# A change to a kernel

A Trainium2 kernel in raw Bass. Each change is traced through the code before it is run; then its result is given, and at the end why.

## The inputs

From the reference program:

~~~python
D_MODEL = 1024
BATCH = 1
SEQ = 512
DEPTH = 1
DEC_BATCH = 1
DEC_SEQ = 512
PAST_LEN = 128
GRID_W = 64
N_MIXERS = 3
EPS = 1e-6
NA_HEADS = 16
NA_HEAD_DIM = D_MODEL // NA_HEADS
NA_MAX_KH = 8
NA_KW = 16
POOL_WINDOWS = (2, 4, 8, 16)
POOL_GROUPS = 4
POOL_GROUP_DIM = D_MODEL // POOL_GROUPS
GLA_HEADS = 4
GLA_DK = D_MODEL // 2
GLA_DV = D_MODEL
GLA_HEAD_K = GLA_DK // GLA_HEADS
GLA_HEAD_V = GLA_DV // GLA_HEADS
GLA_GATE_RANK = 16
GLA_GATE_TAU = 16.0
GLA_CHUNK = 64
GLA_IN_WIDTH = 2 * GLA_DK + 2 * GLA_DV + 2 * GLA_GATE_RANK
N_EXPERTS = 16
EC_CAPACITY = 2
D_EXPERT = 2048
kernel_name = 'hybrid_bidir_encoder_na_pool_gla_ec'
_drawn_inputs = setup_inputs
def setup_inputs(seed: int = 0) -> dict:
    key = jax.random.key(seed)
    ks = jax.random.split(key, 24)
    n_a, n_b, n_c = _mixer_counts()
    nrm = jax.random.normal
    f32 = jnp.float32
    return {
        'x_prompt': nrm(ks[0], (BATCH, SEQ, D_MODEL), f32),
        'x_sample': nrm(ks[1], (DEC_BATCH, DEC_SEQ, D_MODEL), f32),
        'norm_mix_g': 1.0 + 0.02 * nrm(ks[2], (DEPTH, D_MODEL), f32),
        'norm_ffn_g': 1.0 + 0.02 * nrm(ks[3], (DEPTH, D_MODEL), f32),
        'final_norm_g': 1.0 + 0.02 * nrm(ks[4], (D_MODEL,), f32),
        'na_w_qkv': nrm(ks[5], (n_a, D_MODEL, 3 * D_MODEL), f32) * D_MODEL ** -0.5,
        'na_rpb': 0.02 * nrm(ks[6], (n_a, NA_HEADS, 2 * NA_MAX_KH - 1, 2 * NA_KW - 1), f32),
        'na_w_o': nrm(ks[7], (n_a, D_MODEL, D_MODEL), f32) * D_MODEL ** -0.5,
        'pool_w': nrm(ks[8], (n_b, POOL_GROUPS, POOL_GROUP_DIM, POOL_GROUP_DIM), f32) * POOL_GROUP_DIM ** -0.5,
        'pool_scale': 1.0 + 0.02 * nrm(ks[9], (n_b, D_MODEL), f32),
        'gla_w_in': nrm(ks[10], (n_c, D_MODEL, GLA_IN_WIDTH), f32) * D_MODEL ** -0.5,
        'gla_w_gate_f': nrm(ks[11], (n_c, GLA_GATE_RANK, GLA_DK), f32) * GLA_GATE_RANK ** -0.5,
        'gla_b_gate_f': 0.1 * nrm(ks[12], (n_c, GLA_DK), f32),
        'gla_w_gate_b': nrm(ks[13], (n_c, GLA_GATE_RANK, GLA_DK), f32) * GLA_GATE_RANK ** -0.5,
        'gla_b_gate_b': 0.1 * nrm(ks[14], (n_c, GLA_DK), f32),
        'gla_norm_g': 1.0 + 0.02 * nrm(ks[15], (n_c, GLA_DV), f32),
        'gla_w_o': nrm(ks[16], (n_c, GLA_DV, D_MODEL), f32) * GLA_DV ** -0.5,
        'router_w': nrm(ks[17], (DEPTH, D_MODEL, N_EXPERTS), f32) * D_MODEL ** -0.5,
        'moe_w_gate': nrm(ks[18], (DEPTH, N_EXPERTS, D_MODEL, D_EXPERT), f32) * D_MODEL ** -0.5,
        'moe_w_up': nrm(ks[19], (DEPTH, N_EXPERTS, D_MODEL, D_EXPERT), f32) * D_MODEL ** -0.5,
        'moe_w_down': nrm(ks[20], (DEPTH, N_EXPERTS, D_EXPERT, D_MODEL), f32) * D_EXPERT ** -0.5,
    }
def setup_inputs(seed=0):
    import zlib
    import numpy as np
    out = dict(_drawn_inputs(seed))
    spreads = {}
    factors = {'norm_mix_g': 5.91, 'norm_ffn_g': 3.479, 'final_norm_g': 2.87, 'na_rpb': 7.863}
    for name, (base, spread) in spreads.items():
        noise = np.random.default_rng([zlib.crc32(name.encode()), seed]).standard_normal(out[name].shape)
        drawn = base * np.exp(spread * noise) if base else spread * noise
        out[name] = __import__('jax').numpy.asarray(drawn.astype(out[name].dtype))
    for name, factor in factors.items():
        out[name] = (out[name] * factor).astype(out[name].dtype)
    return out
~~~

## The kernel

This version passes the check below. Parts that the changes do not touch are left out, as marked.

~~~python
import numpy as np
import concourse.bass as bass
from concourse import mybir
from contextlib import ExitStack
F32 = mybir.dt.float32
F32R = mybir.dt.float32r
U32 = mybir.dt.uint32
ALU = mybir.AluOpType
ACT = mybir.ActivationFunctionType
AX = mybir.AxisListType
P = 128
D = 1024
T = 512
TRUNKS = 2
GRID_W = 64
ROWS = T // GRID_W
KW = 16
KH = 8
HEADS = 16
HD = D // HEADS
E = 16
CAP = 2 * T // E
F = 2048
EPS = 1e-6
MASKED = -1e30
KC = D // P
TILES = T // P
QCOLS = GRID_W // TILES
WIN = 2 * P
WIN_COL = [min(max(QCOLS * i - KW // 2, 0), GRID_W - WIN // ROWS) for i in range(TILES)]
KIND = [0, 1, 1, 2]
PAIRED = 2
HALF_TILES = TILES // 2
GROUP = 4
GROUPS = HEADS // GROUP
GC = GROUP * HD
RAW_SLOTS = 8
SLOTS = 4
PAIR = 2048
HALF = F // 2
BANK = 512
LINE = 512
FRONT_Q = TRUNKS * GROUPS
GU_PAIRS = 8
# ... lines 45 to 55 left out
SLOT = {"pre": dict(q=0, k=1), "first": dict(v=2, q=3, k=0), "inner": dict(v=1, w=2, q=3, k=0), "last": dict(v=1, w=2, o=3)}
FRONT_PAIRS = TRUNKS * len(PAIRS)
ROUTER_BANKS = (2, 6)
NORM_BANKS = (2, 3, 6, 7)
FIRST_BANKS = (5, 2, 3, 6, 7, 4, 0, 1)
# ... lines 61 to 66 stand in the diff
    if g is None:
        return at
    return at + pre + {"first": 0, "inner": first + (g - 1) * inner, "last": first + (GROUPS - 2) * inner}[stage_name(g)]
def turn(b, g, job):
    jobs = STAGES["pre" if g is None else stage_name(g)]
    at = [n for n, _ in jobs].index(job)
    bank = jobs[at][1]
# ... lines 74 to 78 left out
HT_AFTER = 6
QUARTER = 32
# ... lines 81 to 86 stand in the diff
    wqkv_v = w_qkv.rearrange("(k p) n -> p k n", p=P)
    wo_v = w_o.rearrange("(k p) n -> p k n", p=P)
    with ExitStack() as ctx:
        def sb(name, shape, dt=F32):
            return ctx.enter_context(nc.sbuf_tensor(name, shape, dt))
        def sem(name):
            return ctx.enter_context(nc.semaphore(name))
        ident = sb("ident", [P, P])
        rw = sb("rw", [P, KC, QUARTER])
        adder = sb("adder", [P, E])
        aff = sb("aff", [P, TILES, 2, TRUNKS * E])
# ... lines 98 to 110 left out
        topv = sb("topv", [LISTS, CAP])
        topi = sb("topi", [LISTS, CAP], U32)
        topt_all = sb("topt", [P, 3, CAP], U32)
        gv_all = sb("gv", [P, 2, CAP])
        gi = sb("gi", [LISTS, 2, CAP])
        topt, gv = topt_all[0:LISTS, :, :], gv_all[0:LISTS, :, :]
        pick = topt_all[:, :, 0:TRUNKS * E].bitcast(F32)
        lows = topt_all[:, 0:2, TRUNKS * E:CAP].bitcast(F32)
# ... lines 119 to 124 stand in the diff
            ut_high = front.enter_context(nc.sbuf_tensor("ut_high", [P, KC * T], F32R, align_bytes=LINE))
            ut_rest = front.enter_context(nc.sbuf_tensor("ut_rest", [P, KC * T], F32R, align_bytes=LINE))
        xt_high, xt_rest = sb_line("xt_high", [P, D], F32R), sb_line("xt_rest", [P, D], F32R)
# ... lines 128 to 132 left out
        xh = sb_line("xh", [P, TILES, D])
        arena = sb_line("arena", [P, TILES, D])
        early = sb_line("early", [P, TILES * D])
        v = sb_line("v", [P, TILES, GC])
        grow = sb_line("grow", [P, D])
        with ExitStack() as attention:
            v_off = attention.enter_context(nc.sbuf_tensor("v_off", [P, TILES - 1, GC], F32, align_bytes=LINE))
            bias_sb = attention.enter_context(nc.sbuf_tensor("bias_sb", [P, 2, 3, WIN], F32, align_bytes=LINE))
            ot_high = attention.enter_context(nc.sbuf_tensor("ot_high", [P, 2, T], F32R, align_bytes=LINE))
            ot_rest = attention.enter_context(nc.sbuf_tensor("ot_rest", [P, 2, T], F32R, align_bytes=LINE))
# ... lines 143 to 145 left out
        kt = early[:, 2 * T:4 * T].rearrange("p (m t) -> p m t", m=2)
        bias_of = (bias_sb, early[:, 4 * T:4 * T + PAIRED * 3 * WIN].rearrange("p (a c k) -> p a c k", a=PAIRED, c=3))
        scores = [arena[:, r, :].rearrange("p (i k) -> p i k", i=TILES) for r in (3, 0)]
# ... lines 149 to 155 stand in the diff
        silu = xh[:, 1, :]
# ... lines 157 to 161 left out
        ps = ctx.enter_context(nc.psum_tensor("ps", [P, 8 * BANK], F32))
        def bank(b, n=1):
            return ps[:, b * BANK:(b + n) * BANK]
# ... lines 165 to 172 left out
        raw_in = [sem(f"raw_in{j}") for j in range(RAW_SLOTS)]
        voff_in = sem("voff_in")
        h_out = sem("h_out")
        u_out = sem("u_out")
        gathered = sem("gathered")
# ... lines 178 to 182 left out
        high_done = sem("high_done")
        rest_done = sem("rest_done")
        pair_used = sem("pair_used")
# ... lines 186 to 195 left out
        scaled = sem("scaled")
# ... lines 197 to 201 left out
        max_done = sem("max_done")
# ... lines 203 to 216 left out
        lg_step = sem("lg_step")
        lexp_done = sem("lexp_done")
        aff_done = sem("aff_done")
        afft_mm = sem("afft_mm")
        top_step = sem("top_step")
# ... lines 222 to 228 stand in the diff
        last_in = sem("last_in")
# ... lines 230 to 248 left out
        def wait_copied(eng, b, g, job):
            bank, before = turn(b, g, job)
            eng.wait_ge(free[bank], before + 1)
# ... lines 252 to 254 left out
        def head_count(b, g):
            return HEADS * b + GROUP * g
        @block.sync
        def _(sp):
# ... lines 259 to 262 left out
            def gate_up_rows(e, h, jj):
                rows_ = (w_gate, w_up)[jj % 2][bass.ds(e * D + (jj // 2) * 2 * P, 2 * P), h * HALF:(h + 1) * HALF]
                return rows_.rearrange("(k p) n -> p k n", p=P)
            def down_rows(e, h, jj):
                return w_down[bass.ds(e * F + h * HALF + jj * 2 * P, 2 * P), :].rearrange("(k p) n -> p k n", p=P)
            def load_pair(e, i, src):
                sp.wait_ge(rest_done, SLOTS * (body_q(e, i) - RAW_SLOTS // SLOTS) + i % SLOTS + 1)
                r = i % RAW_SLOTS
                sp.dma_start(raws[r].rearrange("p (k n) -> p k n", k=src.shape[1]), src).then_inc(raw_in[r], 16)
            def load_first(i):
                if i < SLOTS:
                    return load(FRONT_Q, i, gate_up_rows(0, 0, i))
                if i < SLOTS + 2:
                    sp.wait_ge(voff_in, 32 * TRUNKS * GROUPS)
                elif i == SLOTS + 2:
# ... lines 278 to 283 stand in the diff
                if n >= FRONT_PAIRS:
                    return load_first(n - FRONT_PAIRS)
                what, g = PAIRS[n % len(PAIRS)]
                if what == "w":
                    src = wo_v[:, 2 * g:2 * g + 2, :]
                else:
                    c = "qkv".index(what) * D + g * GC
                    src = wqkv_v[:, :, c:c + GC]
# ... lines 292 to 317 left out
            for b in range(TRUNKS):
# ... lines 319 to 333 left out
                load_bias(b, GROUPS, 1)
# ... lines 335 to 346 stand in the diff
                for n in (2 * c, 2 * c + 1):
                    i = 2 * (n % 2)
                    sp.dma_start(h_rows[c][:, i:i + 2, :], h_dram[2 * n * P:2 * (n + 1) * P, :].rearrange("(i p) d -> p i d", p=P)).then_inc(h_in[n], 16)
                for jj in (2 * c, 2 * c + 1):
                    load_pair(E - 1, GU_PAIRS + D_PAIRS + jj, down_rows(E - 1, 1, jj))
            for t in range(FIN_TILES):
                sp.wait_ge(fin_done, t + 1)
# ... lines 354 to 357 left out
        def _(pool):
# ... lines 359 to 365 left out
            for b in range(TRUNKS):
                if b:
                    pool.wait_ge(u_out, 32 * b)
                    pool.wait_ge(h_out, 16 * b)
                    pool.dma_start(*rows_of(xh, x, b)).then_inc(xh_in, 16)
                if b + 1 < TRUNKS:
                    pool.wait_ge(s_mm, HEADS * (b + 1))
                    for i in range(TILES):
# ... lines 374 to 379 stand in the diff
                pool.dma_start(src, out).then_inc(h_out, 16)
                pool.wait_ge(grow_in, 16)
                for i in range(TILES):
                    pool.wait_ge(scaled, TILES * b + i + 1)
                    nc.gpsimd.tensor_tensor(arena[:, i, :], arena[:, i, :], grow[:, :], ALU.mult).then_inc(xs_done, 1)
                    if i % 2:
                        pool.wait_ge(xs_done, TILES * b + i + 1)
                        out, src = rows_of(arena, u_dram, b, i - 1, i + 1)
# ... lines 388 to 399 stand in the diff
                    gather(e + 1)
                if e:
                    pool.wait_ge(scattered, 16 * e)
                    pool.sem_inc(ys_free, 1)
                pool.wait_ge(ys_done, e + 2)
                pool.indirect_dma_start(h_dram, bass.IndirectOffsetOnAxis(ap=rows[:, e:e + 1], axis=0), ys, None,
                                        compute_op=ALU.add).then_inc(scattered, 16)
# ... lines 407 to 413 left out
        def _(act):
            def high(q, j):
                act.wait_ge(raw_in[j], 16 * (q + 1))
                nc.scalar.copy(w_high[:, j, :], raw[:, j, :]).then_inc(high_done, 1)
# ... lines 418 to 422 left out
            def root(c):
                act.wait_ge(var_done, c + 2)
                cols = slice(TILES * c, TILES * (c + 1) if c < 3 * TRUNKS else TILES * c + 1)
# ... lines 426 to 448 left out
            def next_high(b, g, what, last_job, q):
                wait_full(act, b, g, last_job)
                high(q, SLOT["pre" if g is None else stage_name(g)][what])
# ... lines 452 to 478 left out
            def scale_h(b):
                act.wait_ge(rstd_done, b + 1)
                act.wait_ge(rt_used, TILES * (b + 1))
                for i in range(TILES):
                    at = TILES * (TRUNKS + b) + i
                    nc.scalar.activation(arena[:, i, :], xh[:, i, :], ACT.Copy, scale=rstd[:, at:at + 1]).then_inc(scaled, 1)
            def exp_logits(b):
                act.wait_ge(lg_step, 3 * (b + 1))
                nc.scalar.activation(lg[:, :, :], lg[:, :, :], ACT.Exp).then_inc(lexp_done, 1)
            def group(b, g):
                A = head_count(b, g)
                kind = stage_name(g)
# ... lines 491 to 503 stand in the diff
                    copy_pt(A, 1)
# ... lines 505 to 523 left out
                else:
# ... lines 525 to 527 left out
                    split_ot(A, g, 0)
# ... lines 529 to 535 stand in the diff
            first_root(0)
# ... lines 537 to 544 left out
            for b in range(TRUNKS):
# ... lines 546 to 556 left out
                for i in range(1, TILES - 1):
# ... lines 558 to 563 stand in the diff
                h_squares(b, TILES - 1)
                root(TRUNKS + b)
                copy_part(b, TILES - 1)
                if b + 1 == TRUNKS:
                    exp_logits(b)
# ... lines 569 to 587 stand in the diff
            def hidden_high(s):
                act.wait_ge(ht_mm, s + 1)
                nc.scalar.copy(ht_high[:, :], bank(6, 2)).then_inc(hth_done, 1)
            def result(e, used_by_down):
                act.wait_ge(pair_used, used_by_down)
                act.wait_ge(ys_free, e + 1)
                nc.scalar.activation(ys, bank(4, 2), ACT.Copy, scale=gate_w[:, bass.ds(e, 1)]).then_inc(ys_done, 1)
# ... lines 595 to 606 stand in the diff
            hidden_high(0)
            act.wait_ge(gate_done, TRUNKS)
# ... lines 609 to 646 left out
        def _(dve):
            def rest(q, j, r=None):
                dve.wait_ge(high_done, SLOTS * q + j + 1)
                nc.vector.tensor_tensor(w_rest[:, j, :], raws[j if r is None else r], w_high[:, j, :].bitcast(F32), ALU.subtract).then_inc(rest_done, 1)
# ... lines 651 to 749 left out
            def split_x(b):
                for kc in range(KC):
                    dve.wait_ge(uth_done, KC * b + kc + 1)
                    k = NORM_BANKS[kc % 4] if b else FIRST_BANKS[kc]
                    nc.vector.scalar_tensor_tensor(out=ut_rest[:, kc * T:(kc + 1) * T], in0=bank(k),
                                                   scalar=g_col[:, kc:kc + 1], in1=ut_high[:, kc * T:(kc + 1) * T].bitcast(F32),
                                                   op0=ALU.mult, op1=ALU.subtract).then_inc(utr_done, 1)
            def before_groups(b):
                copy_k(b, None, 0)
                rest(SLOTS * b + 1, 0)
                copy_k(b, None, 1)
            def group(b, g):
# ... lines 762 to 786 stand in the diff
                    rest(at, SLOT[kind]["v"])
# ... lines 788 to 801 left out
                    rest(at, SLOT[kind]["q"])
# ... lines 803 to 810 stand in the diff
                    biased(A, b, g, 3)
# ... lines 812 to 822 left out
                    if b + 1 < TRUNKS:
                        x_squares(b + 1, 3)
# ... lines 825 to 831 stand in the diff
                    add_out(b, g, "o", 5, 7)
# ... lines 833 to 836 left out
                        x_scale(b + 1, 2, 3)
# ... lines 838 to 843 stand in the diff
            rest(0, 0)
            split_x(0)
            for j in range(1, SLOTS):
                rest(0, j)
            before_groups(0)
# ... lines 849 to 854 stand in the diff
            for b in range(TRUNKS):
# ... lines 856 to 878 left out
                nc.vector.reciprocal(lstat[:, b, 2, :], lstat[:, b, 1, :]).then_inc(aff_done, 1)
                dve.wait_ge(aff_done, 3 * b + 2)
                nc.vector.tensor_tensor(aff[:, :, :, b * E:(b + 1) * E],
                                        lg[:, :, :].rearrange("p i (a n) -> p i a n", a=1).broadcast_to([P, TILES, 2, E]),
                                        lstat[:, b, 2, :].rearrange("p (i a n) -> p i a n", a=1, n=1).broadcast_to([P, TILES, 2, E]),
                                        ALU.mult).then_inc(aff_done, 1)
# ... lines 885 to 943 stand in the diff
                dve.wait_ge(hth_done, s + 1)
                nc.vector.tensor_tensor(ht_rest[:, :], bank(6, 2), ht_high[:, :].bitcast(F32), ALU.subtract).then_inc(htr_done, 1)
# ... lines 946 to 954 stand in the diff
            with dve.Fori(0, E - 1) as e:
                rests(e, AHEAD, HT_AFTER)
# ... lines 957 to 998 left out
        def _(pe):
# ... lines 1000 to 1048 left out
            def score(A, b, g, hh):
# ... lines 1050 to 1058 left out
                for i in range(HALF_TILES):
                    tile = HALF_TILES * half + i
                    lo = WIN_COL[tile] * ROWS
                    for a in range(PAIRED):
                        at, on = (HALF_TILES * a + i) * WIN, slice(a * HD, (a + 1) * HD)
# ... lines 1064 to 1073 left out
            def values(A, b, g, hh):
                p, half = hh // 2, hh % 2
                pe.wait_ge(pt_dve, A + hh + 1)
                pe.wait_ge(pt_act, A + hh + 1)
                if half == 0 and not (isinstance(A, int) and A + hh == 0):
                    pe.wait_ge(ot_done, 2 * (GROUPS * b + g) + p)
                if hh == 0:
# ... lines 1081 to 1086 stand in the diff
                    for c in range(2):
                        for a in range(PAIRED):
                            at, head = (HALF_TILES * a + i) * WIN + c * P, PAIRED * p + a
# ... lines 1090 to 1093 left out
            def group(b, g):
                A = head_count(b, g)
                kind = stage_name(g)
# ... lines 1097 to 1132 left out
                    project_t(b, g, "k1", n + 3)
# ... lines 1134 to 1139 stand in the diff
                    score(A, b, g, 3)
# ... lines 1141 to 1150 left out
                    pe.wait_ge(ot_done, 2 * (GROUPS * b + g + 1))
# ... lines 1152 to 1155 left out
                    turn_h(b, 1)
# ... lines 1157 to 1162 stand in the diff
                    project_out(b, g, "o", 7, 8, n + 2)
# ... lines 1164 to 1169 left out
                    quarter_logits(b, 3)
# ... lines 1171 to 1176 stand in the diff
                    if i >= 2:
                        pe.wait_ge((rt_act, rt_dve)[half], TILES * b + i - 1)
                    for kc in range(half * KC // 2, (half + 1) * KC // 2):
# ... lines 1180 to 1182 left out
            def quarter_logits(b, i):
                pe.wait_ge(rw_done, 3)
                pe.wait_ge(rt_act, TILES * b + i + 1)
                for step in range(KC // QUARTERS):
                    if step:
                        pe.wait_ge(rt_dve, TILES * b + i + 1)
                    for j in range(QUARTERS):
                        kc = QUARTERS * step + j
# ... lines 1191 to 1209 left out
            for i in range(TILES):
                pe.wait_ge(xe_done, i + 1)
                for kc in range(KC):
                    last = nc.tensor.transpose(bank(FIRST_BANKS[kc])[:, i * P:(i + 1) * P], early_t[:, i, kc * P:(kc + 1) * P], ident[:, :])
                    if i == TILES - 1:
                        last.then_inc(xt_front, 1)
# ... lines 1216 to 1237 stand in the diff
                    pe.wait_ge(htr_done, before)
                for kc in range(KC):
                    last = nc.tensor.transpose(bank(6, 2)[:, kc * P:(kc + 1) * P], xg[:, kc * P:(kc + 1) * P], ident[:, :])
                    if kc % (KC // 2) == KC // 2 - 1:
                        last.then_inc(xt_mm, 1)
            def gate_up(s, q_of, first=0, end=GU_PAIRS):
                for i in range(first, end):
                    j = i % SLOTS
                    pe.wait_ge(rest_done, SLOTS * q_of(i) + j + 1)
                    for k in range(2):
                        kc = 2 * (i // 2) + k
                        at = slice(kc * P, (kc + 1) * P)
                        last = products([(bank(2 * (i % 2) + n), xt_high[:, at], xt_rest[:, at], *w(j, k * HALF + n * BANK, BANK),
                                          kc == 0, kc == KC - 1) for n in range(2)])
                    last.then_inc(pair_used, 1)
            def down(s, h, q_of, lo, first=0, end=D_PAIRS, lhs=(ht_high, ht_rest)):
                pe.wait_ge(htr_done, s + 1)
                for i in range(lo + first, lo + end):
# ... lines 1256 to 1262 left out
                    last.then_inc(pair_used, 1)
            def hidden_t(s):
                pe.wait_ge(hid_done, s + 1)
                for c in range(HALF // P):
# ... lines 1267 to 1278 stand in the diff
                gate_up(2 * e + 1, at(0))
                rows_t(e + 1, 2 * e + 1)
                pe.wait_ge(ys_done, e + 1)
                down(2 * e, 0, at(0), 8)
                pe.wait_ge(xtr_done, e + 3)
# ... lines 1284 to 1343 left out
~~~

## The check

Each version is built for the chip and then run in the instruction-level simulator with its race detector on. The run must end, and the outputs must be finite and agree with the reference within bounds. A version can fail by a data race, a semaphore race, a deadlock, NaN or inf, wrong values, a read of memory that it has not written, or a refusal by the build. The simulator fills memory that was never written with NaN and refuses most reads of bytes that still belong to an earlier tile.

## Change 1, to the kernel above

~~~diff
--- before.py
+++ after.py
@@ -61,6 +61,8 @@
 K_BANK = 5
 def stage_name(g):
     return {0: "first", GROUPS - 1: "last"}.get(g, "inner") if isinstance(g, int) else "inner"
+def b_last(b, kind):
+    return b + 1 < TRUNKS or kind != "last"
 def jobs_before(b, g, bank):
     pre, first, inner, last = (sum(k == bank for _, k in STAGES[n]) for n in ("pre", "first", "inner", "last"))
     at = b * (pre + first + (GROUPS - 2) * inner + last)
@@ -81,6 +83,10 @@
 QUARTERS = P // QUARTER
 PART_AT = P
 LISTS = 2 * TRUNKS * E
+EARLY_BANK = 5
+LIST_BANKS = (4, 6)
+TABLE_BANKS = (4, 7)
+ROW_BANKS = (6, 4)
 def encoder_kernel(nc, x, g_mix, g_ffn_col, g_ffn, g_fin, w_qkv, bias, w_o, router_w, w_gate, w_up, w_down, identity, y):
     h_dram = nc.dram_tensor("h_rows", [TRUNKS * T, D], F32).ap()
     u_dram = nc.dram_tensor("u_rows", [TRUNKS * T, D], F32).ap()
@@ -119,6 +125,7 @@
         part_lg = gv_all[:, :, :].rearrange("p a s -> p (a s)")
         gate_w = sb("gate_w", [P, E])
         rows = sb("rows", [P, E], U32)
+        first_rows_at = sb("first_rows_at", [CAP, 1], U32)
         def sb_line(name, shape, dt=F32):
             return ctx.enter_context(nc.sbuf_tensor(name, shape, dt, align_bytes=LINE))
         with ExitStack() as front:
@@ -149,7 +156,10 @@
         pt = arena[:, 2, :]
         rt = (v[:, :, :].rearrange("p i n -> p (i n)"), arena[:, 1, :])
         squares_junk = arena[:, 3, :]
-        affw = v_off[0:LISTS, 0, :]
+        lists_at = 4 * T + PAIRED * 3 * WIN
+        affws = (early[0:LISTS, lists_at:lists_at + T // 2], v_off[0:LISTS, 0, :])
+        early_rows = bias_sb[0:CAP, :, :, :].rearrange("p a c k -> p (a c k)")[:, 0:D]
+        early_xt = v_off[:, 1:3, :].rearrange("p a n -> p (a n)")
         xg = xh[:, 0, :]
         raws = [raw[:, j, :] for j in range(SLOTS)] + [raw_more[:, 0, :], raw_more[:, 1, :],
                                                        early[:, 0:PAIR], early[:, PAIR:2 * PAIR]]
@@ -222,7 +232,13 @@
         top_done = sem("top_done")
         route_mm = sem("route_mm")
         route_done = sem("route_done")
+        first_done = sem("first_done")
         gate_done = sem("gate_done")
+        early_in = sem("early_in")
+        early_mm = sem("early_mm")
+        early_xt_done = sem("early_xt_done")
+        early_done = sem("early_done")
+        early_silu = sem("early_silu")
         xt_mm, xth_done, xtr_done = sem("xt_mm"), sem("xth_done"), sem("xtr_done")
         silu_done, hid_done = sem("silu_done"), sem("hid_done")
         ht_mm, hth_done, htr_done = sem("ht_mm"), sem("hth_done"), sem("htr_done")
@@ -278,6 +294,7 @@
                     sp.wait_ge(s_mm, HEADS * TRUNKS)
                 else:
                     sp.wait_ge(max_done, TILES * HEADS * TRUNKS)
+                    sp.wait_ge(top_done, 4)
                 src = gate_up_rows(0, 0, i)
                 sp.dma_start(raws[i].rearrange("p (k n) -> p k n", k=src.shape[1]), src).then_inc(raw_in[i], 16)
             def load_nth(n):
@@ -335,12 +352,15 @@
             def load_run(e, i, rows_of, of, h, count):
                 for jj in range(count):
                     load_pair(e, i + jj, rows_of(of, h, jj))
+            for r in range(GU_PAIRS):
+                sp.wait_ge(pair_used, r + 1)
+                src = gate_up_rows(0, 1, r)
+                sp.dma_start(raws[r].rearrange("p (k n) -> p k n", k=src.shape[1]), src).then_inc(raw_in[r], 16)
             with sp.Fori(0, E - 1) as e:
-                load_run(e, 0, gate_up_rows, e, 1, GU_PAIRS)
                 load_run(e, GU_PAIRS, down_rows, e, 0, D_PAIRS)
                 load_run(e, GU_PAIRS + D_PAIRS, gate_up_rows, e + 1, 0, GU_PAIRS)
                 load_run(e, 2 * GU_PAIRS + D_PAIRS, down_rows, e, 1, D_PAIRS)
-            load_run(E - 1, 0, gate_up_rows, E - 1, 1, GU_PAIRS)
+                load_run(e + 1, 0, gate_up_rows, e + 1, 1, GU_PAIRS)
             load_run(E - 1, GU_PAIRS, down_rows, E - 1, 0, D_PAIRS)
             sp.wait_ge(scattered, 16 * (E - 1))
             for c in range(TRUNKS):
@@ -374,6 +394,10 @@
                         if i == 2:
                             pool.wait_ge(max_done, TILES * HEADS * (b + 1))
                         pool.dma_start(early_t[:, i, :], x[(b + 1) * T + i * P:(b + 1) * T + (i + 1) * P, :]).then_inc(xe_in[b + 1][i], 16)
+                if b + 1 == TRUNKS:
+                    pool.wait_ge(route_done, 1)
+                    pool.wait_ge(max_done, TILES * (head_count(b, GROUPS - 1) + PAIRED))
+                    pool.indirect_dma_start(early_rows, None, u_dram[0:T, :], bass.IndirectOffsetOnAxis(ap=rows[0:CAP, 0:1], axis=0)).then_inc(early_in, 16)
                 for k in full:
                     pool.wait_ge(free[k], jobs_before(b + 1, None, k))
                 out, src = rows_of(xh, h_dram, b)
@@ -388,12 +412,16 @@
                         pool.dma_start(src, out).then_inc(u_out, 16)
             load_grow(g_fin)
             def gather(e):
+                if e == 0:
+                    pool.indirect_dma_start(xg[0:CAP, :], None, u_dram, bass.IndirectOffsetOnAxis(ap=first_rows_at[:, :], axis=0)).then_inc(gathered, 16)
+                    return
                 pool.indirect_dma_start(xg, None, u_dram, bass.IndirectOffsetOnAxis(ap=rows[:, e:e + 1], axis=0)).then_inc(gathered, 16)
             pool.sem_inc(ys_free, 1)
             pool.wait_ge(u_out, 32 * TRUNKS)
             pool.wait_ge(h_out, 16 * TRUNKS)
+            pool.wait_ge(first_done, 1)
+            gather(0)
             pool.wait_ge(route_done, TRUNKS)
-            gather(0)
             for e in range(E - 1):
                 if e + 1 < E:
                     pool.wait_ge(xt_mm, 2 * (e + 1))
@@ -491,13 +519,15 @@
                 at = SLOTS * b + g + 1
                 exponentials(A, 0)
                 act.wait_ge(full[K_BANK], jobs_before(b, g, K_BANK))
-                high(at, 1 if kind == "first" else 0)
+                if b_last(b, kind):
+                    high(at, 1 if kind == "first" else 0)
                 copy_v(b, g, 0)
                 exponentials(A, 1)
                 copy_v(b, g, 1)
                 shift_v(b, g)
                 copy_pt(A, 0)
-                next_high(b, g, "v", "v1", at)
+                if b_last(b, kind):
+                    next_high(b, g, "v", "v1", at)
                 if kind == "first":
                     exponentials(A, 2)
                     copy_q(b, g, 0)
@@ -529,7 +559,8 @@
                     copy_pt(A, 2)
                     copy_pt(A, 3)
                     split_ot(A, g, 1)
-                    next_high(b, g, "w", "w7", at)
+                    if b_last(b, kind):
+                        next_high(b, g, "w", "w7", at)
             act.sem_inc(ys_done, 1)
             nc.scalar.preload_act_table(ACT.Sqrt)
             x_squares(0, 0)
@@ -558,6 +589,9 @@
                     copy_part(b, i - 1)
                     copy_h(b, i)
                     h_squares(b, i)
+                    if i == 1 and b + 1 == TRUNKS:
+                        act.wait_ge(early_mm, 1)
+                        nc.scalar.copy(early_xt, bank(EARLY_BANK)).then_inc(early_xt_done, 1)
                 nc.scalar.preload_act_table(ACT.Sqrt)
                 copy_h(b, TILES - 1)
                 copy_part(b, TILES - 2)
@@ -569,19 +603,23 @@
                     scale_h(b)
                 if b + 1 < TRUNKS:
                     split_x(b + 1)
-                next_high(b, GROUPS - 1, "o", "o7", SLOTS * (b + 1))
+                if b + 1 < TRUNKS:
+                    next_high(b, GROUPS - 1, "o", "o7", SLOTS * (b + 1))
                 if b + 1 < TRUNKS:
                     exp_logits(b)
                     scale_h(b)
                     before_groups(b + 1)
             def step_silu(s, used_by_gate_up):
                 act.wait_ge(pair_used, used_by_gate_up)
+                if isinstance(s, int) and s == 0:
+                    nc.scalar.activation(silu[CAP:P, :], ps[0:CAP, 0:HALF], ACT.Silu).then_inc(silu_done, 1)
+                    return
                 nc.scalar.activation(silu, bank(0, 2), ACT.Silu).then_inc(silu_done, 1)
             def rows_high(e):
                 if isinstance(e, int) and e == 0:
                     for n in range(2):
                         act.wait_ge(xt_mm, n + 1)
-                        nc.scalar.copy(xt_high[:, n * BANK:(n + 1) * BANK], bank(6 + n)).then_inc(xth_done, 1)
+                        nc.scalar.copy(early_xt[:, n * WIN:(n + 1) * WIN], bank(ROW_BANKS[n])[:, 0:WIN]).then_inc(xth_done, 1)
                     return
                 act.wait_ge(xt_mm, 2 * (e + 1))
                 nc.scalar.copy(xt_high[:, :], bank(6, 2)).then_inc(xth_done, 1)
@@ -595,12 +633,16 @@
             def highs(e, lo, hi):
                 for i in range(lo, hi):
                     q, before = (FRONT_Q + i // SLOTS, 0) if e is None else (body_q(e, i), body_turn(e, i))
-                    act.wait_ge(pair_used, SLOTS * (q - FRONT_Q - 1) + i % SLOTS + 1)
+                    if not (isinstance(e, int) and e == 0 and i < SLOTS):
+                        act.wait_ge(pair_used, SLOTS * (q - FRONT_Q - 1) + i % SLOTS + 1)
                     act.wait_ge(raw_in[i % RAW_SLOTS], 16 * ((FRONT_Q if i % RAW_SLOTS < SLOTS else 0) + before + 1))
                     nc.scalar.copy(w_high[:, i % SLOTS, :], raws[i % RAW_SLOTS]).then_inc(high_done, 1)
             nc.scalar.preload_act_table(ACT.Silu)
+            act.wait_ge(early_done, 1)
+            act.wait_ge(h_out, 16 * TRUNKS)
+            nc.scalar.activation(silu[0:CAP, :], ps[CAP:P, 0:HALF], ACT.Silu).then_inc(early_silu, 1)
             rows_high(0)
-            highs(None, SLOTS, GU_PAIRS)
+            act.sem_inc(high_done, GU_PAIRS)
             highs(0, 0, 2)
             step_silu(0, GU_PAIRS - 1)
             highs(0, 2, HT_AFTER)
@@ -762,25 +804,46 @@
                 A = head_count(b, g)
                 kind = stage_name(g)
                 at = SLOTS * b + g + 1
+                picking = b if isinstance(g, int) and b + 1 == TRUNKS else 0
                 biased(A, b, g, 0)
                 normalise_rows(A, 0)
-                rest(at, 1 if kind == "first" else 0)
+                if picking and kind == "first":
+                    fill_lists(0)
+                if picking and kind == "last":
+                    best_eight(0, 6)
+                if b_last(b, kind):
+                    rest(at, 1 if kind == "first" else 0)
                 biased(A, b, g, 1)
                 normalise_rows(A, 1)
+                if picking and kind == "last":
+                    best_eight(0, 7)
+                    tables(0)
                 copy_pt(A, 0)
                 if kind == "first":
                     biased(A, b, g, 2)
                     rest(at, SLOT[kind]["v"])
+                    if picking:
+                        best_eight(0, 0)
                     normalise_rows(A, 2)
                     copy_pt(A, 1)
+                    if picking:
+                        best_eight(0, 1)
                     biased(A, b, g, 3)
                     normalise_rows(A, 3)
+                    if picking:
+                        best_eight(0, 2)
                     copy_k(b, g, 0)
                     split_ot(b, g, 0)
+                    if picking:
+                        best_eight(0, 3)
                     copy_pt(A, 2)
                     copy_pt(A, 3)
+                    if picking:
+                        best_eight(0, 4)
                     rest(at, SLOT[kind]["q"])
                     copy_k(b, g, 1)
+                    if picking:
+                        best_eight(0, 5)
                     split_ot(b, g, 1)
                 elif kind == "inner":
                     add_out(b, g, "w", 0, 1)
@@ -803,8 +866,11 @@
                     copy_k(b, g, 1)
                 else:
                     biased(A, b, g, 2)
+                    if picking:
+                        merge(0)
                     add_out(b, g, "w", 0, 1)
-                    rest(at, SLOT[kind]["v"])
+                    if b_last(b, kind):
+                        rest(at, SLOT[kind]["v"])
                     add_out(b, g, "w", 1, 2)
                     normalise_rows(A, 2)
                     copy_pt(A, 1)
@@ -825,7 +891,8 @@
                         mean_square(b + 1)
                     copy_h(b, 0)
                     add_out(b, g, "o", 3, 5)
-                    rest(at, SLOT[kind]["w"])
+                    if b_last(b, kind):
+                        rest(at, SLOT[kind]["w"])
                     copy_h(b, 1)
                     if b + 1 < TRUNKS:
                         one_over_rms(b + 1, True)
@@ -838,6 +905,50 @@
                     add_out(b, g, "o", 7, 8)
                     if b + 1 < TRUNKS:
                         x_scale(b + 1, 3, 4)
+            count = 0
+            n = TRUNKS * E
+            def link(instruction):
+                nonlocal count
+                count += 1
+                instruction.then_inc(top_step, 1)
+                dve.wait_ge(top_step, count)
+            def fill_lists(b):
+                dve.wait_ge(afft_mm, b + 1)
+                for h in range(2):
+                    half = slice(h * ROWS // 2, (h + 1) * ROWS // 2)
+                    link(nc.vector.tensor_copy(affws[b][h * n:(h + 1) * n, :].rearrange("e (r i c) -> e r i c", r=ROWS // 2, i=TILES),
+                                               bank(LIST_BANKS[b])[h * n:(h + 1) * n, :].rearrange("e (i c r) -> e r i c", i=TILES, r=ROWS)[:, half, :, :]))
+            def best_eight(b, k):
+                best = topv[:, 8 * k:8 * k + 8]
+                link(nc.vector.max(best, affws[b]))
+                link(nc.vector.max_index(topi[:, 8 * k:8 * k + 8], best, affws[b]))
+                if k + 1 < CAP // 8:
+                    link(nc.vector.match_replace(affws[b], best, affws[b], -1.0))
+            def tables(b):
+                link(nc.vector.tensor_scalar(topt[:, 0, :], topi[:, :], GRID_W - 1, ROWS.bit_length() - 1, ALU.bitwise_and, ALU.logical_shift_left))
+                link(nc.vector.tensor_scalar(topt[:, 1, :], topi[:, :], GRID_W.bit_length() - 1, None, ALU.logical_shift_right))
+                link(nc.vector.tensor_tensor(topt[:, 2, :], topt[:, 0, :], topt[:, 1, :], ALU.bitwise_or))
+                for table, src in ((gv, topv), (gi, topt[:, 2, :])):
+                    for h in range(2):
+                        lists = slice(h * n, (h + 1) * n)
+                        order = src[lists, :] if h == 0 else src[lists, ::-1]
+                        nc.vector.tensor_copy(table[lists, :, :], order.rearrange("e (a s) -> e a s", a=1).broadcast_to([n, 2, CAP])).then_inc(top_done, 1)
+            def merge(b):
+                dve.wait_ge(route_mm, b + 1)
+                merged = bank(TABLE_BANKS[b])[:, 0:4 * n].rearrange("p (k h n) -> p k h n", k=2, h=2)
+                (low_v, low_i), (high_v, high_i) = (lows[:, 0, :], lows[:, 1, :]), (merged[:, 0, 1, :], merged[:, 1, 1, :])
+                link(nc.vector.tensor_copy(lows[:, :, :], merged[:, :, 0, :]))
+                link(nc.vector.tensor_tensor(pick[:, 0, :], high_v, low_v, ALU.is_gt))
+                link(nc.vector.scalar_tensor_tensor(out=pick[:, 1, :], in0=high_i, scalar=float(ROWS // 2), in1=low_i, op0=ALU.add, op1=ALU.subtract))
+                link(nc.vector.tensor_tensor(pick[:, 2, :], pick[:, 0, :], pick[:, 1, :], ALU.mult))
+                if b:
+                    nc.vector.scalar_tensor_tensor(out=first_rows_at[:, :], in0=pick[0:CAP, 2, b * E:b * E + 1], scalar=float(b * T),
+                                                   in1=low_i[0:CAP, b * E:b * E + 1], op0=ALU.add, op1=ALU.add).then_inc(first_done, 1)
+                on, of = slice(b * CAP, (b + 1) * CAP), slice(b * E, (b + 1) * E)
+                nc.vector.scalar_tensor_tensor(out=rows[on, :], in0=pick[on, 2, of], scalar=float(b * T), in1=low_i[on, of],
+                                               op0=ALU.add, op1=ALU.add).then_inc(route_done, 1)
+                nc.vector.tensor_tensor(gate_w[on, :], high_v[on, of], low_v[on, of], ALU.max).then_inc(gate_done, 1)
+                dve.wait_ge(gate_done, b + 1)
             for i in (1, 3):
                 x_squares(0, i)
                 first_over_rms(i - 1)
@@ -849,6 +960,7 @@
             nc.vector.memset(rw[:, :, E:QUARTER], 0.0).then_inc(rw_done, 1)
             dve.wait_ge(const_in, 16 * 2)
             nc.vector.tensor_reduce(adder[:, :], ident[:, :].rearrange("p (j n) -> p n j", j=QUARTERS)[:, 0:E, :], AX.X, ALU.add).then_inc(rw_done, 1)
+            nc.vector.memset(aff[:, :, :, :], 0.0)
             dve.wait_ge(rw_in, 16 * 2)
             nc.vector.tensor_tensor(rw[:, :, 0:E], rw[:, :, 0:E], gf_col[:, :].rearrange("p (k a) -> p k a", a=1).broadcast_to([P, KC, E]),
                                     ALU.mult).then_inc(rw_done, 1)
@@ -885,59 +997,18 @@
                 dve.wait_ge(aff_done, 3 * b + 3)
                 if b + 1 < TRUNKS:
                     before_groups(b + 1)
-            count = 0
-            def link(instruction):
-                nonlocal count
-                count += 1
-                instruction.then_inc(top_step, 1)
-                dve.wait_ge(top_step, count)
-            dve.wait_ge(afft_mm, 1)
-            n = TRUNKS * E
-            for h in range(2):
-                half = slice(h * ROWS // 2, (h + 1) * ROWS // 2)
-                link(nc.vector.tensor_copy(affw[h * n:(h + 1) * n, :].rearrange("e (r i c) -> e r i c", r=ROWS // 2, i=TILES),
-                                           bank(0)[h * n:(h + 1) * n, :].rearrange("e (i c r) -> e r i c", i=TILES, r=ROWS)[:, half, :, :]))
+            fill_lists(1)
             for k in range(CAP // 8):
-                best = topv[:, 8 * k:8 * k + 8]
-                link(nc.vector.max(best, affw))
-                link(nc.vector.max_index(topi[:, 8 * k:8 * k + 8], best, affw))
-                if k + 1 < CAP // 8:
-                    link(nc.vector.match_replace(affw, best, affw, -1.0))
-            link(nc.vector.tensor_scalar(topt[:, 0, :], topi[:, :], GRID_W - 1, ROWS.bit_length() - 1, ALU.bitwise_and, ALU.logical_shift_left))
-            link(nc.vector.tensor_scalar(topt[:, 1, :], topi[:, :], GRID_W.bit_length() - 1, None, ALU.logical_shift_right))
-            link(nc.vector.tensor_tensor(topt[:, 2, :], topt[:, 0, :], topt[:, 1, :], ALU.bitwise_or))
-            for table, src in ((gv, topv), (gi, topt[:, 2, :])):
-                for h in range(2):
-                    lists = slice(h * n, (h + 1) * n)
-                    order = src[lists, :] if h == 0 else src[lists, ::-1]
-                    nc.vector.tensor_copy(table[lists, :, :], order.rearrange("e (a s) -> e a s", a=1).broadcast_to([n, 2, CAP])).then_inc(top_done, 1)
-            dve.wait_ge(route_mm, 1)
-            merged = bank(1)[:, 0:4 * n].rearrange("p (k h n) -> p k h n", k=2, h=2)
-            (low_v, low_i), (high_v, high_i) = (lows[:, 0, :], lows[:, 1, :]), (merged[:, 0, 1, :], merged[:, 1, 1, :])
-            link(nc.vector.tensor_copy(lows[:, :, :], merged[:, :, 0, :]))
-            link(nc.vector.tensor_tensor(pick[:, 0, :], high_v, low_v, ALU.is_gt))
-            link(nc.vector.scalar_tensor_tensor(out=pick[:, 1, :], in0=high_i, scalar=float(ROWS // 2), in1=low_i, op0=ALU.add, op1=ALU.subtract))
-            link(nc.vector.tensor_tensor(pick[:, 2, :], pick[:, 0, :], pick[:, 1, :], ALU.mult))
-            for b in range(TRUNKS):
-                on, of = slice(b * CAP, (b + 1) * CAP), slice(b * E, (b + 1) * E)
-                nc.vector.scalar_tensor_tensor(out=rows[on, :], in0=pick[on, 2, of], scalar=float(b * T), in1=low_i[on, of],
-                                               op0=ALU.add, op1=ALU.add).then_inc(route_done, 1)
-            for b in range(TRUNKS):
-                on, of = slice(b * CAP, (b + 1) * CAP), slice(b * E, (b + 1) * E)
-                nc.vector.tensor_tensor(gate_w[on, :], high_v[on, of], low_v[on, of], ALU.max).then_inc(gate_done, 1)
-            dve.wait_ge(gate_done, TRUNKS)
+                best_eight(1, k)
+            tables(1)
+            merge(1)
             def step_hidden(s):
                 if isinstance(s, int) and s == 0:
                     dve.wait_ge(pair_used, GU_PAIRS)
+                    dve.wait_ge(early_silu, 1)
                 dve.wait_ge(silu_done, s + 1)
                 nc.vector.tensor_tensor(hid, bank(2, 2), silu, ALU.mult).then_inc(hid_done, 1)
             def rows_rest(e):
-                if isinstance(e, int) and e == 0:
-                    for n in range(2):
-                        at = slice(n * BANK, (n + 1) * BANK)
-                        dve.wait_ge(xth_done, n + 1)
-                        nc.vector.tensor_tensor(xt_rest[:, at], bank(6 + n), xt_high[:, at].bitcast(F32), ALU.subtract).then_inc(xtr_done, 1)
-                    return
                 dve.wait_ge(xth_done, e + 2)
                 nc.vector.tensor_tensor(xt_rest[:, :], bank(6, 2), xt_high[:, :].bitcast(F32), ALU.subtract).then_inc(xtr_done, 1)
             def hidden_rest(s):
@@ -946,9 +1017,8 @@
             def rests(e, lo, hi):
                 for i in range(lo, hi):
                     rest(FRONT_Q + i // SLOTS if e is None else body_q(e, i), i % SLOTS, i % RAW_SLOTS)
-            rows_rest(0)
-            rest(FRONT_Q, SLOT["last"]["o"])
-            rests(None, SLOTS, GU_PAIRS)
+            dve.sem_inc(rest_done, GU_PAIRS)
+            dve.sem_inc(xtr_done, 2)
             rests(0, 0, 2)
             step_hidden(0)
             rests(0, 2, AHEAD)
@@ -1081,6 +1151,10 @@
                     wait_copied(pe, b, g, "v0")
                     wait_copied(pe, b, g, "v1")
                     pe.wait_ge(voff_in, 32 * (GROUPS * b + g + 1))
+                if isinstance(A, int) and A + hh == HEADS:
+                    pe.wait_ge(top_step, 2)
+                if isinstance(A, int) and A + hh == 2 * HEADS - GROUP:
+                    pe.wait_ge(gate_done, 1)
                 for i in range(HALF_TILES):
                     tile = HALF_TILES * half + i
                     row = WIN_COL[tile] * ROWS
@@ -1134,6 +1208,8 @@
                 else:
                     score(A, b, g, 2)
                     pe.wait_ge(ot_done, 2 * (GROUPS * b + g))
+                    if b + 1 == TRUNKS:
+                        turn_tables(0)
                     project_out(b, g, "w", 0, 2, n + 1)
                     values(A, b, g, 0)
                     turn_probabilities(A, 1)
@@ -1157,6 +1233,8 @@
                     project_out(b, g, "o", 5, 6, n + 2)
                     logits(b, 0)
                     project_out(b, g, "o", 6, 7, n + 2)
+                    if b + 1 == TRUNKS:
+                        turn_early_rows(b)
                     quarter_logits(b, 1)
                     turn_h(b, 2)
                     turn_h(b, 3, (0,))
@@ -1171,6 +1249,41 @@
                     if b + 1 < TRUNKS:
                         turn_x(b + 1, 2, KC)
                     logits(b, 3)
+            def turn_lists(b):
+                pe.wait_ge(aff_done, 3 * (b + 1))
+                for i in range(TILES):
+                    last = nc.tensor.transpose(bank(LIST_BANKS[b])[0:LISTS, i * P:(i + 1) * P], aff[:, i, :, :].rearrange("p h e -> p (h e)"), ident[:, :])
+                last.then_inc(afft_mm, 1)
+            def turn_tables(b):
+                pe.wait_ge(top_done, 4 * (b + 1))
+                for k, table in enumerate((gv, gi)):
+                    last = nc.tensor.transpose(bank(TABLE_BANKS[b])[:, k * LISTS:(k + 1) * LISTS], table[:, :, :].rearrange("e a s -> e (a s)"),
+                                               ident[0:LISTS, 0:LISTS])
+                last.then_inc(route_mm, 1)
+            def turn_early_rows(b):
+                pe.wait_ge(early_in, 16)
+                wait_copied(pe, b, GROUPS - 1, "o4")
+                for kc in range(KC):
+                    last = nc.tensor.transpose(bank(EARLY_BANK)[:, kc * CAP:(kc + 1) * CAP], early_rows[:, kc * P:(kc + 1) * P], ident[0:CAP, 0:CAP])
+                last.then_inc(early_mm, 1)
+            def whole_gate_up(kc, gate_at, up_at):
+                i, k = 2 * (kc // 2), kc % 2
+                lhs = early_xt[:, kc * CAP:(kc + 1) * CAP]
+                for n in range(2):
+                    cols = slice(k * HALF + n * BANK, k * HALF + (n + 1) * BANK)
+                    gate = nc.tensor.matmul(bank(n)[gate_at, :], lhs, raws[i][:, cols], start=kc == 0, stop=kc == KC - 1)
+                    up = nc.tensor.matmul(bank(2 + n)[up_at, :], lhs, raws[i + 1][:, cols], start=kc == 0, stop=kc == KC - 1)
+                return gate, up
+            def early_gate_up(kc):
+                for r in (2 * (kc // 2), 2 * (kc // 2) + 1):
+                    pe.wait_ge(raw_in[r], 16 * ((FRONT_Q if r < SLOTS else 0) + 1))
+                return whole_gate_up(kc, slice(CAP, P), slice(0, CAP))
+            def first_gate_up(first, end):
+                for kc in range(first, end):
+                    gate, up = whole_gate_up(kc, slice(0, CAP), slice(CAP, P))
+                    if kc % 2:
+                        gate.then_inc(pair_used, 1)
+                        up.then_inc(pair_used, 1)
             def turn_h(b, i, halves=(0, 1)):
                 for half in halves:
                     wait_copied(pe, b, GROUPS - 1, f"o{2 * i + half}")
@@ -1216,22 +1329,29 @@
             before_groups(0)
             for b in range(TRUNKS):
                 if b:
-                    pe.wait_ge(lg_step, 3 * b)
+                    turn_lists(0)
                 group(b, 0)
                 with pe.Fori(1, GROUPS - 1) as g:
                     group(b, g)
                 group(b, GROUPS - 1)
                 if b + 1 < TRUNKS:
                     before_groups(b + 1)
-            pe.wait_ge(aff_done, 3 * TRUNKS)
-            for i in range(TILES):
-                last = nc.tensor.transpose(bank(0)[0:LISTS, i * P:(i + 1) * P], aff[:, i, :, :].rearrange("p h e -> p (h e)"), ident[:, :])
-            last.then_inc(afft_mm, 1)
-            pe.wait_ge(top_done, 4)
-            for k, table in enumerate((gv, gi)):
-                last = nc.tensor.transpose(bank(1)[:, k * LISTS:(k + 1) * LISTS], table[:, :, :].rearrange("e a s -> e (a s)"),
-                                           ident[0:LISTS, 0:LISTS])
-            last.then_inc(route_mm, 1)
+            pe.wait_ge(early_xt_done, 1)
+            wait_copied(pe, TRUNKS - 1, GROUPS - 1, "o6")
+            wait_copied(pe, TRUNKS - 1, GROUPS - 1, "o7")
+            early_gate_up(0)
+            turn_lists(1)
+            for kc in range(1, KC):
+                _, last = early_gate_up(kc)
+            last.then_inc(early_done, 1)
+            turn_tables(1)
+            def first_rows():
+                pe.wait_ge(gathered, 16)
+                for kc in range(KC):
+                    n, at = kc // (KC // 2), kc % (KC // 2) * CAP
+                    last = nc.tensor.transpose(bank(ROW_BANKS[n])[:, at:at + CAP], xg[0:CAP, kc * P:(kc + 1) * P], ident[0:CAP, 0:CAP])
+                    if kc % (KC // 2) == KC // 2 - 1:
+                        last.then_inc(xt_mm, 1)
             def rows_t(e, before):
                 pe.wait_ge(gathered, 16 * (e + 1))
                 if before is not None:
@@ -1267,12 +1387,12 @@
                     last = nc.tensor.transpose(bank(6, 2)[:, c * P:(c + 1) * P], hid[:, c * P:(c + 1) * P], ident[:, :])
                 last.then_inc(ht_mm, 1)
             for _ in range(24):
-                nc.tensor.transpose(bank(2)[:, 0:P], ident[:, :], ident[:, :])
-            rows_t(0, None)
-            pe.wait_ge(xtr_done, 1)
-            gate_up(0, lambda i: FRONT_Q + i // SLOTS, 0, GU_PAIRS // 2)
-            pe.wait_ge(xtr_done, 2)
-            gate_up(0, lambda i: FRONT_Q + i // SLOTS, GU_PAIRS // 2, GU_PAIRS)
+                nc.tensor.transpose(bank(EARLY_BANK)[:, 0:P], ident[:, :], ident[:, :])
+            first_rows()
+            pe.wait_ge(xth_done, 1)
+            first_gate_up(0, KC // 2)
+            pe.wait_ge(xth_done, 2)
+            first_gate_up(KC // 2, KC)
             hidden_t(0)
             with pe.Fori(0, E - 1) as e:
                 at = lambda s: lambda i: body_q(e, s + i)
~~~

### Trace

1. The hunks in order:
- `b_last` and bank tables: lists in banks 4/6, tables in 4/7, row transposes in 6/4, early rows in 5.
- Buffers: `first_rows_at`; `affws` in `early[0:64, 3584:3840]` and `v_off[0:64, 0]`; `early_rows` on `bias_sb`; `early_xt` on `v_off[:, 1:3]`.
- New semaphores `first_done`, `early_*`.
- SP: `top_done` wait before raw 7; expert 0's second-half loads follow `pair_used`; later runs move inside the loop.
- Pool: early gather of 64 rows; `gather(0)` takes 64 rows.
- ACT and DVE: the last group's weight splits are dropped, `sem_inc` replaces them; the top-k work for trunk 0 is spread over trunk 1.
- PE: `turn_lists`, `turn_tables`, `turn_early_rows`, and unsplit fp32 gate/up in two 64-row halves.

2. Does the trunk 0 list overlap live data? `lists_at` = 2048 + 2*3*256 = 3584, past the early bias view, ending at 3840 of 4096. `raws[7]` covers 2048:4096. Its load waits `top_done` 4, whose increments sit in `tables(0)`, after `best_eight(0, 7)` on the same DVE queue with linked waits. The overwrite is ordered.

3. Trunk 1 columns of `aff` did not exist when `turn_lists(0)` reads all 32 pairs. `memset(aff)` precedes every `aff` write on DVE, and PE waits `aff_done` 3. Zero lists give finite values, and `merge(0)` uses only `of` = 0:16 on partitions 0:64. Trunk 1's later write to `aff` follows `afft_mm` >= 1, waited on in `fill_lists(0)`.

4. Bank 4 in trunk 1. `turn_lists(0)` writes it after `aff_done` 3. `values` at A+hh = 16 waits `top_step` 2, exactly the two list copies. `turn_tables(0)` follows `ot_done`, and `values` at A+hh = 28 waits `gate_done` 1, the last instruction of `merge(0)`. The stage table is left out; the printed waits agree with bank 4 being the value bank.

5. Can these waits form a cycle? In the last group DVE runs `best_eight(0, 6)`, biased 1, `best_eight(0, 7)`, tables, `copy_pt(A, 0)`, biased 2, merge. PE issues score 2, then `turn_tables(0)`, then `values`. Merge needs `route_mm`, which needs `top_done`; both come before the first `values`. No cycle appears.

6. `gv` aliases `part_lg`. PE reads `gv` in `turn_tables(0)` before any quarter logits of trunk 1, and the Trainium skill states that matmuls complete in program order. ACT's copies of parts follow those matmuls. `tables(1)` comes after `afft_mm` 2, hence after `aff_done` 6 and the logits. Both directions are closed.

7. Early gather: route_done 1 means `rows[0:64]` is written, and pool waited `u_out` 32 at b = 1, so `u_dram[0:512]` has landed. `max_done` 4*(28+2) = 120 covers heads 28 and 29, the pair that uses `bias_sb`; 1024 of its 1536 columns are taken. `early_mm` follows all `values` on PE, so writing `v_off[:, 1:3]` is safe. ACT waits `early_mm` at i = 1 only after `copy_part(b, 0)`, so `logits(b, 0)` ahead of the transposes is not starved.

8. Do the dropped splits break counts? Group (1, 3) has `at` = 8. ACT drops k, v, w, o: four. DVE drops the same four, including `rest(FRONT_Q, SLOT["last"]["o"])`. With the four of `highs(None, SLOTS, GU_PAIRS)` that makes eight, and both `sem_inc` add 8. Counts go 32 to 40; `rest(10, 0)` waits `high_done` 41. `load_pair(0, 8)` waits `rest_done` 4*10 + 1 = 41. The old splits were consumed by finished projections, so the sequencer increment cannot overtake one.

9. Raw slots. `early_gate_up` waits 16*9 for r < 4 and 16*1 above. At kc = 1 the returned gate is the n = 1 gate, last reader of `raws[0]`, incrementing to 1; up gives 2. At kc = 7 they give 7 and 8. Reload r waits r + 1. `step_silu` at 7 covers the last gate. `highs(0, i < 4)` drops its wait, but ACT has passed `early_done`, after every projection read `w_high`; i = 4 waits 4*2 + 1 = 9. The loop covers e + 1 = 1 to 15.

10. Halves: early gate is in partitions 64:128 and goes to `silu[0:64]`, early up in 0:64. The first pass has gate in 0:64 to `silu[64:128]`, up in 64:128. So `hid` row p pairs its own gate and up, and `rows[:, 0]` has trunk 0 in 0:64 and trunk 1 in 64:128. The skill's zero region is bank by written quadrants, so the second `start` leaves the first half's bits alone. DVE waits `early_silu` and `silu_done`.

11. Could `first_gate_up` collide with the early read, or `rows_high(0)` rewrite `early_xt` too soon? ACT takes `early_done`, reads banks 0 and 1, then copies rows; PE waits `xth_done`. Both closed. Row banks 6 and 4: bank 6's lists were read before `first_done` and the gather; bank 4's last contents, the logits, were read before `aff_done` 6, which `turn_lists(1)` awaits. `silu` lies on `xh`, and ACT waits `h_out` 32.

12. `early_gate_up(0)` writes banks 0 to 3 before the `aff_done` 6 wait that formerly preceded such writes. Banks 0 and 1: the o6 and o7 waits point there. Banks 2 and 3 held transposes, whose copies PE awaited through `rt_act` and `rt_dve` in `quarter_logits(b, 3)`. `ROUTER_BANKS` = (2, 6) is the remaining concern: where logits of trunk 1 rest is in omitted lines. Trunk 0's `turn_x(b + 1, 2, KC)` already overwrites those banks between logits, and `turn_lists(1)` on bank 6 waits `aff_done`, which fits a safe reuse but does not prove it.

13. Gather counts: `gather(0)` 16, and `gather(1)` waits `xt_mm` 2 and `route_done` 2. `xtr_done` gets 2, `rows_rest(1)` waits `xth_done` 3. These agree.

14. No printed line yields a failure. The riskiest new access is `early_gate_up(0)` on bank 2; the transposes are closed by the `rt_act`/`rt_dve` waits, the logits only partly visible. The forecast is a pass, with a bank 2 race the main alternative.

Verdict before the run: it passes the check (chance of passing: 72 in 100).

### Result

The version failed with a data race.

~~~text
RaceCondition: Single-core race (core 0)
WRITE(xh) without proper synchronization with prior op READ(xh) which is Activation instruction #314, but this WRITE is only synchronized with Activation instructions through #312.
Prior Instruction I-1207 : ACT Activation out=[dt.float32@arena_set+1024:[[4096, 128], [1, 1024]]] in=[dt.float32@xh_set+1024:[[4096, 128], [1, 1024]], 0, dt.float32@rstd_set+13:[[28, 128], [1, 1]], 0] func=ActivationFunctionType.Copy  update:S[scaled]++1
Current Instruction I-1213 : ACT Activation wait:S[h_out]>=32 out=[dt.float32@xh_set+1024:[[4096, 64], [1, 1024]]] in=[dt.float32@ps_set+262144:[[4096, 64], [1, 1024]], 0, 1, 0] func=ActivationFunctionType.Silu  update:S[early_silu]++1
~~~

## Trying a fix

Both numbers count ACT instructions. I-1207, #314, is the `scale_h(1)` step for `i` = 1: it reads `xh[:, 1, :]` and increments `scaled`. I-1213 writes `silu[0:CAP, :]`, the same bytes, while ACT is only known finished through #312. The new early Silu waits for `early_done` and `h_out` 32. `early_done` ends PE work that needs no scaled rows of trunk 1, and `h_out` follows the DMA of unscaled `xh`; neither follows trunk 1's `scaled` counts. Formerly the first `silu` write came after a gather, hence after `u_out` and all `scaled` counts. A repair must order the write after that read. Waiting for `scaled` 8 on ACT does so and keeps the early Silu ahead of the gather. The later `silu[CAP:P, :]` write still follows the gather.

~~~diff
--- before.py
+++ after.py
@@ -641,4 +641,5 @@
             act.wait_ge(early_done, 1)
             act.wait_ge(h_out, 16 * TRUNKS)
+            act.wait_ge(scaled, TILES * TRUNKS)
             nc.scalar.activation(silu[0:CAP, :], ps[CAP:P, 0:HALF], ACT.Silu).then_inc(early_silu, 1)
             rows_high(0)
~~~

Each `scale_h` gives four counts, so `scaled` reaches exactly 8 through ACT instructions issued earlier, and their inputs do not need the early Silu. The wait therefore cannot deadlock and covers #314. No count or space changes. The early matmuls had already finished in the failing run, so bank 2 is less of a worry. What remains is a fault hidden behind this one, in the half-row pass, the moved raw loads or the bank 4 and bank 7 reuse; the printed waits appear to order these. Chance of passing: 84 in 100.

The patched version read memory that it had not written, or went out of bounds.

~~~text
RuntimeError: Attempt to read data for sbuf tensor xt_high (id: 33) accessed memory that's potentially conflicting with
  - ut_high (line 132, 
~~~

### A second try, on top of the first

The run shows the first fault gone: the race no longer stops it, and a fault it hid appears. The message, cut after "line 132,", reports a read of `xt_high` whose bytes still belong to `ut_high`. The change makes `rows_high(0)` write only `early_xt`, and `dve.sem_inc(xtr_done, 2)` replaces the subtractions into `xt_rest`. Yet the loop's `gate_up(2 * e + 1, at(0))` at `e` = 0 still multiplies expert 0's second weight half by `xt_high` and `xt_rest`, before `rows_t(1)`. Both tiles are unwritten. A repair must supply all 128 columns per block: trunk 0 from the first `early_xt`, copied and subtracted before its overwrite, and trunk 1 from the second. Real `xtr_done` counts replace the false two, and PE waits for them before the loop. The half-row passes stay.

~~~diff
--- before.py
+++ after.py
@@ -161,4 +161,7 @@
         early_rows = bias_sb[0:CAP, :, :, :].rearrange("p a c k -> p (a c k)")[:, 0:D]
         early_xt = v_off[:, 1:3, :].rearrange("p a n -> p (a n)")
+        early_xt_k = early_xt.rearrange("p (k n) -> p k n", k=KC)
+        def xt_cols(xt, b):
+            return xt[:, :].rearrange("p (k n) -> p k n", k=KC)[:, :, b * CAP:(b + 1) * CAP]
         xg = xh[:, 0, :]
         raws = [raw[:, j, :] for j in range(SLOTS)] + [raw_more[:, 0, :], raw_more[:, 1, :],
@@ -618,7 +621,11 @@
             def rows_high(e):
                 if isinstance(e, int) and e == 0:
+                    nc.scalar.copy(xt_cols(xt_high, 0), early_xt_k).then_inc(early_xt_done, 1)
+                    act.wait_ge(xtr_done, 1)
                     for n in range(2):
                         act.wait_ge(xt_mm, n + 1)
                         nc.scalar.copy(early_xt[:, n * WIN:(n + 1) * WIN], bank(ROW_BANKS[n])[:, 0:WIN]).then_inc(xth_done, 1)
+                    act.wait_ge(xth_done, 2)
+                    nc.scalar.copy(xt_cols(xt_high, 1), early_xt_k).then_inc(early_xt_done, 1)
                     return
                 act.wait_ge(xt_mm, 2 * (e + 1))
@@ -1020,5 +1027,7 @@
                     rest(FRONT_Q + i // SLOTS if e is None else body_q(e, i), i % SLOTS, i % RAW_SLOTS)
             dve.sem_inc(rest_done, GU_PAIRS)
-            dve.sem_inc(xtr_done, 2)
+            for b in range(TRUNKS):
+                dve.wait_ge(early_xt_done, b + 2)
+                nc.vector.tensor_tensor(xt_cols(xt_rest, b), early_xt_k, xt_cols(xt_high, b).bitcast(F32), ALU.subtract).then_inc(xtr_done, 1)
             rests(0, 0, 2)
             step_hidden(0)
@@ -1396,4 +1405,5 @@
             first_gate_up(KC // 2, KC)
             hidden_t(0)
+            pe.wait_ge(xtr_done, 2)
             with pe.Fori(0, E - 1) as e:
                 at = lambda s: lambda i: body_q(e, s + i)
~~~

Both trunks' columns of `xt_high` and `xt_rest` are now written before the loop reads them, and the totals of `xtr_done` and `xth_done` stay at two. The chain `early_xt_done` 2, `xtr_done` 1, overwrite, `early_xt_done` 3, `xtr_done` 2 has no cycle and guards the reuse of `early_xt`. New risks are the strided views of F32R tiles and tiles in left-out lines that share `v_off` bytes. The loop after this point has not yet run, so a hidden count or raw-slot fault could still show. Chance of passing: 77 in 100.

The patched version passed the check.

The run confirms that both faults are gone in the simulator; the patched version was not run on a chip. The patch cures them and keeps the half-row passes. Waiting for 8 `scaled` counts is more than the race needs: the read of `xh[:, 1, :]` is the sixth. `pe.wait_ge(xtr_done, 2)` was not tested alone, and DVE's later `rests(0, 0, 2)` already stands behind those counts.

## Why change 1 failed

The rule that decides the race is in the first message: program order on ACT does not count as order, so a write after a read there needs a wait or an explicit drain that covers the read. In the kernel before the change, `rows_t(0)`, `gathered`, `u_out` 64 and Pool's waits on `scaled` supplied it.

For the chip, the Trainium skill's PSUM page calls the ScalarE queue strict FIFO and its ScalarE page says back-to-back ACTIVATEs overlap by about 93 ns. Neither settles a write after a read, though two more `scale_h` activations stand between, so harm is unlikely but open.

The rule of the second fault: a tile must be written before it is read, and the simulator refuses most reads of bytes that still belong to an earlier tile. A bare `sem_inc` raises the count and writes nothing, so a read of the tile finds what the memory held before, here bytes of `ut_high`. `rows_high(0)` and `rows_rest(0)` protected the loop's first read before the change.

The trace in hindsight. Step 11 went wrong: "`silu` lies on `xh`, and ACT waits `h_out` 32." It took the store as the only reader of `xh` that mattered. `scale_h` prints `nc.scalar.activation(arena[:, i, :], xh[:, i, :], ...)`, and no wait before the new write reaches trunk 1's `scaled` counts.

Step 13's counts hold, but it took `dve.sem_inc(xtr_done, 2)` as harmless. It did not ask which later line reads the tiles that those counts once stood for. This second fault, which no step named, showed only once the race was mended. Step 14's "No printed line yields a failure" is therefore false: the lines of both faults are printed.

Step 12's doubt about bank 2 did not come true: the patched version leaves those lines as they were and passes, which says nothing of the chip.

To carry over. When a write to a reused buffer is moved ahead of a long dependency chain, list every reader of that buffer, those on the same engine included, and find a wait covering each. When a producer is replaced by a bare `sem_inc`, look for later readers of the bytes it used to write.
